# A change to a kernel

A Trainium2 kernel in raw Bass. Each change is traced through the code before it is run; then its result is given, and at the end why.

## The inputs

From the reference program:

~~~python
D_MODEL = 1024
BATCH = 1
SEQ = 512
DEPTH = 1
DEC_BATCH = 1
DEC_SEQ = 64
PAST_LEN = 512
CHUNK = 64
N_META = 16
QBLOCK = 128
EPS = 1e-6
D_SSM = 2 * D_MODEL
SSM_HEAD_DIM = 64
SSM_HEADS = D_SSM // SSM_HEAD_DIM
SSM_GROUPS = 8
SSM_HPG = SSM_HEADS // SSM_GROUPS
D_STATE = 128
CONV_W = 4
D_CONV = D_SSM + 2 * SSM_GROUPS * D_STATE
ATTN_HEADS = 16
ATTN_HEAD_DIM = 64
D_ATTN = ATTN_HEADS * ATTN_HEAD_DIM
D_FF = 2816
OFF_XBC = D_SSM
OFF_DT = OFF_XBC + D_CONV
OFF_Q = OFF_DT + SSM_HEADS
OFF_K = OFF_Q + D_ATTN
OFF_V = OFF_K + D_ATTN
OFF_F = OFF_V + D_ATTN
OFF_GS = OFF_F + ATTN_HEADS
OFF_GA = OFF_GS + D_MODEL
D_IN_PROJ = OFF_GA + D_MODEL
kernel_name = 'fox_ssd_gated_hybrid_stream'
~~~

The reference program's inputs, by name, type and shape:

~~~text
x_prompt: float32 [1, 512, 1024]
x_sample: float32 [1, 64, 1024]
cache_k: float32 [1, 1, 512, 16, 64]
cache_v: float32 [1, 1, 512, 16, 64]
cache_logf: float32 [1, 1, 512, 16]
state_ssm: float32 [1, 1, 32, 64, 128]
state_conv: float32 [1, 1, 3, 4096]
meta_tokens: float32 [16, 1024]
norm_ffn1: float32 [1, 1024]
ffn1_w_in: float32 [1, 1024, 5632]
ffn1_w_out: float32 [1, 2816, 1024]
norm_mix: float32 [1, 1024]
w_in: float32 [1, 1024, 11312]
conv_w: float32 [1, 4, 4096]
conv_b: float32 [1, 4096]
dt_bias: float32 [1, 32]
a_log: float32 [1, 32]
d_skip: float32 [1, 32]
f_bias: float32 [1, 16]
ssm_norm: float32 [1, 2048]
w_br_ssm: float32 [1, 2048, 1024]
w_br_attn: float32 [1, 1024, 1024]
w_out: float32 [1, 1024, 1024]
norm_ffn2: float32 [1, 1024]
ffn2_w_in: float32 [1, 1024, 5632]
ffn2_w_out: float32 [1, 2816, 1024]
norm_final: float32 [1024]
~~~

## The kernel

This version passes the check below. Parts that the changes do not touch are left out, as marked.

~~~python
from contextlib import ExitStack, contextmanager
import concourse.bass as bass
from concourse import mybir
F32 = mybir.dt.float32
F32R = mybir.dt.float32r
BF16 = mybir.dt.bfloat16
ALU = mybir.AluOpType
ACT = mybir.ActivationFunctionType
AX = mybir.AxisListType
P = 128
D = 1024
SAMPLE = 64
# ... lines 13 to 15 left out
TOK = SAMPLE + PROMPT
PAST = 512
KT = D // P
# ... lines 19 to 29 left out
OFF_K = OFF_Q + D
OFF_V = OFF_K + D
OFF_F = OFF_V + D
OFF_GS = OFF_F + HEADS
OFF_GA = OFF_GS + D
# ... lines 35 to 38 left out
TILES = 5
ROWS = [128, 128, 128, 128, TOK - 512]
HALF = TOK // 2
BANK = 512
PC_CONVW, PC_CONVB, PC_NORM, PC_SSMN, PC_STATE, PC_END = 0, 128, 160, 192, 208, 304
NORM_FFN1, NORM_MIX, NORM_FFN2, NORM_FINAL = range(4)
CS_ = 3
CP_ = CS_ + SAMPLE + 3
# ... lines 47 to 53 stand in the diff
DENSE = TOK - META
DENSE_ROWS = [128, 128, 128, 128, DENSE - 512]
class Count:
# ... lines 57 to 75 left out
class Duo:
    def __init__(self, ffn, q, into, part, n, fast, d, i, c):
        self.ffn, self.q, self.into, self.part, self.n, self.fast = ffn, q, into, part, n, fast
        self.d, self.i, self.c = d, i, c
        self.s, self.b = q % 2, 4 * (q % 2)
        self.last_into = into and n == PARTS[part][1] - 1
        self.nt = KT if into else PARTS[part][1]
        first = (PLAIN_IN[ffn] - 1 - q) % 2 == 0
        self.at = (2048 if first else 0) if into else (2560 if n % 2 else 0)
def duos_of(ffn):
    d, i, c, out = (FF_TILES - PLAIN_IN[0]) * ffn, FF_TILES * ffn, 0, []
    for part, (_, nt) in enumerate(PARTS):
        for into, count in ((True, nt), (False, 4)):
            for n in range(count):
                fast = into and len(out) >= PLAIN_IN[ffn]
# ... lines 91 to 100 left out
        self.duo = Count()
# ... lines 102 to 120 left out
def pieces(duos, ahead=0):
# ... lines 122 to 155 left out
    before = {6: [("rows", 1, 0)] * (g == 0)}
# ... lines 157 to 173 left out
    for at, piece in enumerate(pieces(duos)):
# ... lines 175 to 178 left out
    half = 0
# ... lines 180 to 188 left out
    at = [step[1:3] for step in order].index((0, 2))
    return [("rows", 0, 1)] + order[:at] + [("cache",)] + order[at:]
def gates_window():
    order, half = [], 0
    for at, piece in enumerate(pieces(range(DUOS, DUOS + GATE_DUOS))):
# ... lines 194 to 242 left out
    before = PAST if t == 0 else t * P - SAMPLE
# ... lines 244 to 246 left out
def fox_ssd_hybrid_kernel(nc, x_prompt, x_sample, cache_k, cache_v, cache_logf, state_ssm, state_conv,
# ... lines 248 to 253 left out
    with ctx:
        def sb(name, shape, dt=F32, scope=ctx):
            return scope.enter_context(nc.sbuf_tensor(name, shape, dt))
        def sem(name):
            return ctx.enter_context(nc.semaphore(name))
        def both(name, shape, scope=ctx):
# ... lines 260 to 278 left out
        par = sb("par", [P, PC_END])
        parh = sb("parh", [P, PC_NORM])
# ... lines 281 to 283 left out
        epsb = sb("epsb", [P, 1])
        rcol = sb("rcol", [P, 16])
        ps = ctx.enter_context(nc.psum_tensor("ps", [P, 8 * BANK], F32))
        passed, met = sem("passed"), sem("met")
        def bank(b, n, rows=P, at=0):
            return ps[0:rows, b * BANK + at:b * BANK + at + n]
# ... lines 290 to 308 left out
            F1["full"] = sb("full1", [P, 2, TOK], F32, s)
# ... lines 310 to 316 left out
        with ExitStack() as s:
            sb("xin_behind_hh", [P, (KT + 6) * TOK], F32, s)
            xin = sb("xin", [P, TILES, D], F32, s)
            prow = sb("prow", [P, 3, P], F32, s)
# ... lines 321 to 391 left out
            G2["full"] = sb("full2", [P, 2, DENSE], F32, s)
# ... lines 393 to 422 left out
        x_in = [sem("x_in0"), sem("x_in1")]
        dsk_in = sem("dsk_in")
        par_in, consts, par_T, par_ready = sem("par_in"), sem("consts"), sem("par_T"), sem("par_ready")
# ... lines 426 to 428 left out
        lin_out, act_free, dve_free = sem("lin_out"), sem("act_free"), sem("dve_free")
# ... lines 430 to 458 left out
        wh_part, wl_part, prod_done, snap_ready = sem("wh_part"), sem("wl_part"), sem("prod_done"), sem("snap_ready")
        s1_made, s2_made, s3_made, s4_made = sem("s1_made"), sem("s2_made"), sem("s3_made"), sem("s4_made")
# ... lines 461 to 466 stand in the diff
        def rows_of(w):
            return w[0].rearrange("(k p) n -> p k n", p=P)
# ... lines 469 to 479 left out
        def normed(g):
            return F1["full"][:, 1, :] if g % 2 else bank(6, TOK)
# ... lines 482 to 489 left out
        def added_by(duo, u):
            return PRIMED + base_added[duo.ffn] + KT * duo.part + 2 * duo.n + u + 1
        def place_free(duo, duos, p):
            prev = duos[duo.q - 1]
            if prev.fast:
# ... lines 495 to 510 left out
        root_rows = ps[:, 0:4 * BANK].rearrange("p (a n) -> p a n", a=4)[:, :, HALF:BANK]
        def first_half(w, j):
            return space(w, FFN_DUOS[0][0]).rearrange("p (k c) -> p k c", c=256)[:, :, j * P:(j + 1) * P]
        def turned(f):
            return (4, 6, 2)[f % 3]
        def whole(duo, slots):
# ... lines 517 to 522 stand in the diff
            st = Stream()
            def load(slot, parts):
                sp.wait_ge(split_done, st.duo(PRIMED - 1))
                for dst, src in parts:
                    sp.dma_start(dst, src).then_inc(raw_ready[slot], 16)
# ... lines 528 to 537 left out
            def ffn(e, win, wout, slots):
                for duo in FFN_DUOS[e]:
                    t0, nt = PARTS[duo.part]
                    s = slots[duo.q % 2]
                    if duo.into:
# ... lines 543 to 549 stand in the diff
                            sp.wait_ge(x_in[1], 16 * 5)
                        pair(s, win, c, FF)
                    else:
                        c, m = duo.n * 256, nt // 2
# ... lines 554 to 567 stand in the diff
                     (r(0, 0, KT, SSM_HEADS, 48), winp[:, :, OFF_F:OFF_F + HEADS])])
            def load_mid(i, n):
                if n >= DUOS:
# ... lines 571 to 597 left out
            def store_rows(to_sample, to_prompt, c, src, s):
                to_s = to_sample[0, 0].rearrange("t h d -> t (h d)")[:, bass.ds(c, 256)]
                to_p = to_prompt[0, 0].rearrange("t h d -> t (h d)")[:, bass.ds(c, 256)]
                sp.dma_start(to_s, src[0:64, 0, :]).then_inc(s, 16)
                sp.dma_start(to_p[0:64], src[64:128, 0, :]).then_inc(s, 16)
                sp.dma_start(to_p[64:448].rearrange("(t p) c -> p t c", p=P), src[:, 1:4, :]).then_inc(s, 16)
                sp.dma_start(to_p[448:528], src[0:80, 4, :]).then_inc(s, 16)
            def mid(now, steps):
                for step in flat(steps):
# ... lines 607 to 635 left out
                    elif kind == "cst":
                        sp.wait_ge(cst_ready, i * 2 + (PRIMED + g + 1))
                        for k, dst in enumerate((conv_sample[0, 0], conv_prompt[0, 0])):
                            for c0, n, off in ((0, 256, i * 512 + 256 * g), (256, P, i * 256 + (D_SSM + P * g)),
                                               (384, P, i * 256 + (D_SSM + D + P * g))):
                                sp.dma_start(dst[:, bass.ds(off, n)], cst[:, k, c0:c0 + n]).then_inc(cst_out, 16)
                    elif kind == "s4":
# ... lines 643 to 646 left out
                        for k, dst in enumerate((ssm_sample, ssm_prompt)):
                            sp.dma_start(state_rows(dst, i * 2 + g), sto[:, 2 * k:2 * k + 2, :]).then_inc(sto_out, 16)
# ... lines 649 to 657 left out
                    elif kind == "cache":
                        sp.wait_ge(act_free, i * MID_OUTS + (KT + 1 + OUT_AT[7]))
# ... lines 660 to 685 left out
            for f in range(2, KT + 1, 2):
                c = slice((f - 2) * P, f * P)
# ... lines 688 to 696 left out
        def _(pool):
# ... lines 698 to 703 left out
            pool.sem_inc(z_used, PRIMED)
            def input_first(e, G, k):
                half, m, which = G["half"], 2 * k, (NORM_FFN1, NORM_FFN2)[e]
# ... lines 707 to 716 stand in the diff
                duos = FFN_DUOS[e]
                pool.wait_ge(*((ss_ready, 2) if e else (xt_made, 4)))
                if e == 0:
                    pool.wait_ge(sq_in, TILES)
                for duo in duos:
                    if not duo.fast:
# ... lines 723 to 725 left out
                    pool.wait_ge(raw_ready[slot], raw_loads(duo, slots))
                    pool.wait_ge(wl_part, 2 * duo.d)
                    pool.tensor_tensor(G["sums"][:, 0, :].rearrange("p (k c) -> p k c", k=4), chunk(slot, 2, 1), chunk(slot, 2, 2), ALU.add)\
# ... lines 729 to 748 stand in the diff
                                    fill=-NEG, base=0, pattern=[[0, 2], [-1, P]], channel_multiplier=1))
            link(pool.memset(negmask[0:64, 0, 64:80], 0.0))
            link(pool.memset(mask01[:, :, :], 1.0))
            link(pool.affine_select(out=mask01[:, :, :], in_=mask01[:, :, :], compare_op=ALU.is_ge,
                                    fill=0.0, base=0, pattern=[[0, 2], [1, P]], channel_multiplier=-1))
            link(pool.memset(mask01[0:64, 0, 64:128], 0.0))
            link(pool.memset(scanm[:, :], 1.0))
# ... lines 756 to 762 stand in the diff
            ffn(0, F1, (0, 1))
            pool.wait_ge(dve_free, PRIMED + ADDED)
            pool.dma_start(h_spill, F1["h"][:, :, :].rearrange("p k t -> p (k t)")).then_inc(h_out, 16)
            for dst, src in ((clf[:, :, :], cache_logf[0, 0].rearrange("(a p) h -> p a h", p=P)),
# ... lines 767 to 769 left out
                pool.dma_start(dst, src).then_inc(t_in, 16)
# ... lines 771 to 776 left out
            def split_quarter(slot, c, cols, other):
# ... lines 778 to 787 left out
                k = slice(2 * c, 2 * c + 2)
# ... lines 789 to 792 left out
            def mid(now, steps):
                for step in flat(steps):
# ... lines 795 to 797 left out
                    if kind == "lin" and MID[g] == "z":
# ... lines 799 to 802 left out
                        pool.wait_ge(act_free, freed(i, step[1], t))
                        settle()
                        link(pool.tensor_scalar(zt[0:m, b, :], zt[0:m, b, :], 1.0, None, ALU.add))
                        pool.tensor_tensor(zs[0:m, g, t, :], zt[0:m, b, :], zr[0:m, b, :], ALU.mult).then_inc(z_used, 1)
# ... lines 807 to 873 left out
        def _(act):
            st = Stream()
            chain, full, roots, scaled = Count(), Count(), Count(), Count()
# ... lines 877 to 897 left out
            def square(m, to=None):
# ... lines 899 to 901 left out
                dst = G["ss"][:, :] if m == 0 else to[:, m % 2, :]
                act.activation(dst, G["h"][:, m, :], ACT.Square).then_inc(sq_ready, 1)
# ... lines 904 to 913 left out
            def gain(f):
                act.activation(weighted(f), G["h"][:, f, :], ACT.Copy,
                               scale=par[:, PC_NORM + KT * NORM_FINAL + f:PC_NORM + KT * NORM_FINAL + f + 1]).then_inc(sc_ready, 1)
            def scale_back(f):
                act.wait_ge(fin_T, PRIMED + f + 1)
                for t in range(TILES):
                    m = DENSE_ROWS[t]
                    ins = act.activation(ytok[0:m, t, f * P:(f + 1) * P], bank(2 * (f % 4), P, m, at=t * P), ACT.Copy,
                                         scale=rcol[0:m, t:t + 1])
                ins.then_inc(finb_ready, 1)
            def ffn(e, slots, b):
                last = e == 1
                half, duos = G["half"], FFN_DUOS[e]
                actb, full, hh = G["act"], G["full"], G["hh"]
# ... lines 928 to 939 left out
                def upper_plain(duo):
                    act.wait_ge(raw_ready[slots[duo.s]], raw_loads(duo, slots))
                    act.wait_ge(*space_free(duo, duos))
                    act.activation(space(wh, duo), whole(duo, slots), ACT.Copy).then_inc(hi_ready, 1)
                def snap(duo, which):
                    n, before = duo.s, duos[duo.q - 2] if duo.q > 1 else None
                    act.wait_ge(prod_done, 7 * duo.d + (1, 3, 4, 6)[which])
                    if which == 0:
# ... lines 948 to 953 left out
                    elif which == 1 and before is not None and before.into:
                        act.wait_ge(hid_ready, before.i + 1)
                    dst = (halfway(actb[:, n, :], 1, half), halfway(full[:, n, :], 2, half),
                           halfway(actb[:, n, :], 2, half), halfway(full[:, n, :], 1, half))[which]
                    act.activation(dst, bank(duo.b + (1 if which == 1 else 3), half), ACT.Copy).then_inc(snap_ready, 1)
                def silu(duo):
                    act.wait_ge(a_ready, PRIMED + duo.i + 1)
                    act.activation(actb[:, duo.s, :], actb[:, duo.s, :], ACT.Silu).then_inc(gated, 1)
                def hidden_upper(duo):
                    act.wait_ge(hid_made, duo.i + 1)
                    act.activation(hh[:, duo.n, :], full[:, duo.s, :], ACT.Copy).then_inc(hid_hi, 1)
                st.uses[slots[0]].up(len(duos) // 2 - 1)
# ... lines 966 to 971 stand in the diff
                        act.activation(sq_junk[0:ROWS[t], t % 3, :], xin[0:ROWS[t], t, :], ACT.Square, accum_out=rcol[0:ROWS[t], t:t + 1])\
                            .then_inc(sq_in, 1)
                    act.wait_ge(sq_in, TILES)
                    act.activation(rcol[:, 0:4], rcol[:, 0:4], ACT.Sqrt, scale=1.0 / D, bias=epsb[:, 0:1])
                    act.activation(rcol[0:80, 4:5], rcol[0:80, 4:5], ACT.Sqrt, scale=1.0 / D, bias=epsb[0:80, 0:1]).then_inc(col_root, 1)
                    for k in range(4):
                        input_upper(0, k)
# ... lines 979 to 984 stand in the diff
                for duo in duos:
                    q, prev = duo.q, duos[duo.q - 1] if duo.q else None
                    after = duos[q + 1] if q + 1 < len(duos) else None
                    if duo.fast:
# ... lines 989 to 992 left out
                        if after.fast:
                            upper_x(after)
                        snap(duo, 1)
                        if not after.fast:
                            upper_plain(after)
                        snap(duo, 2)
                        if after.fast:
# ... lines 1000 to 1002 left out
                    elif duo.into:
                        if q == 0 and last:
                            root(b)
                            upper_y(after)
# ... lines 1007 to 1013 stand in the diff
                        if q and after.fast:
                            upper_y(after)
                    else:
                        if duo.n == 0:
                            hidden_upper(prev)
                        if after is None:
                            if not last:
                                split(0, unit_out(duos[q - 1], 1), cols=48)
                        elif after.fast:
                            upper_x(after)
                            upper_y(after)
                        else:
                            upper_plain(after)
                        if duo.part < len(PARTS) - 1:
                            continue
                        for u in range(2):
                            m = 2 * duo.n + u
                            act.wait_ge(dve_free, added_by(duo, u))
                            if not last:
                                upper_g(xuh, m, NORM_MIX, G["h"][:, m, :])
                            square(m, full)
                            if last and m in (5, 6):
                                gain(2 * m - 10)
# ... lines 1037 to 1059 stand in the diff
            act.activation(rcol[:, 0:4], bank(7, 4, at=504), ACT.Sqrt, scale=1.0 / D, bias=epsb[:, 0:1])
            act.activation(rcol[0:80, 4:5], bank(7, 1, 80, at=508), ACT.Sqrt, scale=1.0 / D, bias=epsb[0:80, 0:1]).then_inc(root_ready, 1)
            act.wait_ge(t_pool, 1)
            act.wait_ge(t_in, 64)
            act.wait_ge(lin_out, st.out.up())
            act.activation(in_halves(tx[:, :]), halves(0, 48), ACT.Copy).then_inc(act_free, 1)
            st.act.up()
            def stage(i, n):
# ... lines 1068 to 1077 left out
                if n < JOBS:
# ... lines 1079 to 1083 left out
                    act.activation(scores(t), scores(t), ACT.Exp, scale=-1.0, bias=mx[0:m, n % 4:n % 4 + 1],
                                   accum_out=rsum[0:m, n % 4:n % 4 + 1]).then_inc(p_ready, 1)
            def mid(now, steps):
                for step in flat(steps):
# ... lines 1088 to 1092 left out
                    elif kind == "lin":
# ... lines 1094 to 1097 left out
                        if k == "z":
                            zb = (g + t) % 2
                            act.wait_ge(z_used, i * 10 + (PRIMED + 5 * g + t - 1))
                            if steps is FIRST_STEPS:
                                act.wait_ge(rs_ready, roots())
                                act.activation(zt[0:m, zb, :], bank(b, 256, m), ACT.Tanh, scale=rcol[0:m, 8 + t:9 + t])
                                act.activation(zr[0:m, zb, :], bank(b, 256, m), ACT.Copy, scale=rcol[0:m, t:t + 1]).then_inc(act_free, 1)
                            else:
                                act.activation(zt[0:m, zb, :], bank(b, 256, m), ACT.Tanh, scale=0.5)
                                act.activation(zr[0:m, zb, :], bank(b, 256, m), ACT.Copy).then_inc(act_free, 1)
                        elif k in ("x", "bc"):
# ... lines 1109 to 1114 left out
                            act.activation(xp[:, j, CP_ + HALF - SAMPLE:CW], bank(b + 1, HALF), ACT.Copy).then_inc(act_free, 1)
                        elif k == "v":
                            act.activation(vt[0:m, t, :], bank(b, 256, m), ACT.Copy).then_inc(act_free, 1)
                        elif k in ("q0", "q1"):
                            p = int(k == "q1")
                            act.activation(in_halves(qz[0:HD, 2 * p, :]), halves(b)[0:HD], ACT.Copy, scale=-SCALE)
                            act.activation(in_halves(qz[HD:P, 2 * p + 1, :]), halves(b)[HD:P], ACT.Copy, scale=-SCALE).then_inc(act_free, 1)
                        elif k == "gate":
# ... lines 1123 to 1125 left out
                            act.activation(out[:, HALF - META:], bank(b + 1, HALF), ACT.Tanh, scale=0.5).then_inc(act_free, 1)
                        else:
                            act.activation(in_halves(kT[:, t, :]), halves(b), ACT.Copy).then_inc(act_free, 1)
# ... lines 1129 to 1160 left out
                    elif kind == "tap0":
                        i, j = now + step[3], step[2]
                        act.wait_ge(hist_ready, i * 2 + (g + 1))
                        act.wait_ge(act_free, conv_in(i, g, j))
                        act.wait_ge(cv_done, i * 8 + (PRIMED + 4 * g + j - 1))
                        col = conv_tile(i, g, j)
                        act.activation(cvt[:, j % 2, :], xp[:, j, 0:CO], ACT.Identity, scale=parh[:, bass.ds(col, 1)],
                                       bias=parh[:, bass.ds(col + PC_CONVB, 1)]).then_inc(tap0_ready, 1)
# ... lines 1169 to 1180 left out
                    elif kind == "s1":
# ... lines 1182 to 1196 left out
                        act.activation(eb[0:m, :, 0:m], eb[0:m, :, 0:m], ACT.Exp, scale=-1.0).then_inc(e_ready, 1)
# ... lines 1198 to 1207 left out
                    elif kind == "s3":
                        for j, b in enumerate((6, 4)):
# ... lines 1210 to 1212 left out
                            act.activation(yT[:, j, :], bank(b, TOK), ACT.Copy,
                                           scale=par[:, bass.ds(i * 4 + (PC_SSMN + 2 * g + j), 1)]).then_inc(yT_ready, 1)
# ... lines 1215 to 1245 left out
            def x_upper(dst, k, b):
# ... lines 1247 to 1249 left out
                act.activation(dst[:, bass.ds(k, 1), 0:2 * half], G["full"][:, b:b + 1, :], ACT.Copy).then_inc(xhi_ready, 1)
            for part, dst in enumerate((xah, G["xbh"], xah)):
                act.wait_ge(lin_out, st.out())
                loads = part < 2
                with looped(act, 2, st.all() + stage, [2, 1, 1, 4, 0, 4] + [2 * loads, 2 * loads]) as i:
                    for n, s in enumerate((1, 0)):
                        split(1 - s, st.out())
                        st.duo.up()
                        for u in range(2):
# ... lines 1259 to 1263 left out
                            else:
                                act.wait_ge(dve_free, PRIMED + st.dve())
                                act.activation(dst[:, bass.ds(m, 1), 0:2 * half], G["h"][:, bass.ds(m, 1), :], ACT.Copy).then_inc(xhi_ready, 1)
# ... lines 1267 to 1283 left out
            act.activation(rcol[0:64, 4:5], bank(7, 1, 64, at=508), ACT.Sqrt, scale=1.0 / D, bias=epsb[0:64, 0:1]).then_inc(root_ready, 1)
# ... lines 1285 to 1290 left out
        def _(dve):
            st = Stream()
            chain, full, xhi, nsplit = Count(), Count(), Count(), Count()
# ... lines 1294 to 1308 left out
            def lower_g(dst, hi, m, which):
                dve.wait_ge(xhi_ready, xhi.up())
                dve.scalar_tensor_tensor(out=dst[:, m, 0:2 * half], in0=G["h"][:, m, :],
                                         scalar=par[:, PC_NORM + KT * which + m:PC_NORM + KT * which + m + 1],
                                         in1=hi[:, m, 0:2 * half].bitcast(F32), op0=ALU.mult, op1=ALU.subtract).then_inc(x_ready, 1)
# ... lines 1314 to 1334 left out
            def input_sums(e, k):
                half, which, m = G["half"], (NORM_FFN1, NORM_FFN2)[e], 2 * k + 1
                g = par[:, PC_NORM + KT * which + m:PC_NORM + KT * which + m + 1]
                gk = (G["act"], G["full"])[k // 2][:, k % 2, :]
                t = [G["xtlf"][:, k, n, :] for n in range(4)]
                dve.wait_ge(xt_first, 4 * e + k + 1)
                for n, (out, of, less) in enumerate(((t[1], 2, t[0]), (t[2], 2, halfway(gk, 2, half)), (t[3], 1, t[1]))):
                    ins = dve.scalar_tensor_tensor(out=out, in0=halfway(G["h"][:, m, :], of, half), scalar=g, in1=less,
                                                   op0=ALU.mult, op1=ALU.subtract)
                    if n == 1:
                        link(ins)
                ins.then_inc(xt_made, 1)
            def input_lower(e, k):
                dve.wait_ge(xt_hi, 4 * e + k + 1)
                dve.tensor_tensor(G["xtl"][:, k, :, :], G["xtlf"][:, k, :, :], G["xth"][:, k, :, :].bitcast(F32), ALU.subtract).then_inc(xt_ready, 1)
            def ffn(e, slots):
                last = e == 1
                half, duos = G["half"], FFN_DUOS[e]
                actb, full, hh, hl, sums = G["act"], G["full"], G["hh"], G["hl"], G["sums"]
# ... lines 1354 to 1372 left out
                def lower_plain(duo):
                    dve.wait_ge(hi_ready, nsplit.up())
                    dve.tensor_tensor(space(wl, duo), whole(duo, slots), space(wh, duo).bitcast(F32), ALU.subtract).then_inc(split_done, 1)
                def gate_a(duo):
                    a = in_halves(actb[:, duo.s, :])
                    if duo.fast:
# ... lines 1379 to 1381 left out
                        dve.tensor_tensor(a, a, rs, ALU.mult).then_inc(a_ready, 1)
                    else:
                        dve.wait_ge(lin_out, unit_out(duo, 0))
                        dve.tensor_tensor(a, halves(duo.b, half=half), rs, ALU.mult).then_inc(a_ready, 1)
                def gate_b(duo):
                    a, b = in_halves(actb[:, duo.s, :]), in_halves(full[:, duo.s, :])
                    if duo.fast:
# ... lines 1389 to 1393 left out
                        dve.tensor_tensor(b, b, a, ALU.mult).then_inc(hid_made, 1)
                    else:
                        dve.wait_ge(lin_out, unit_out(duo, 1))
                        dve.wait_ge(gated, duo.i + 1)
                        dve.tensor_tensor(b, halves(duo.b + 2, half=half), a, ALU.mult).then_inc(hid_made, 1)
                def hidden_lower(duo):
                    dve.wait_ge(hid_hi, duo.i + 1)
                    dve.tensor_tensor(hl[:, duo.n, :], full[:, duo.s, :], hh[:, duo.n, :].bitcast(F32), ALU.subtract).then_inc(hid_ready, 1)
                def add_out(duo, u):
                    hm, scaled = G["h"][:, 2 * duo.n + u, :], actb[:, u, :]
                    dve.wait_ge(lin_out, unit_out(duo, u))
                    link(dve.tensor_tensor(in_halves(scaled), halves(duo.b + 2 * u, half=half), rs, ALU.mult))
                    dve.scalar_tensor_tensor(out=hm, in0=scaled, scalar=0.5, in1=hm, op0=ALU.mult, op1=ALU.add).then_inc(dve_free, 1)
# ... lines 1407 to 1419 stand in the diff
                    lower_x(duos[1])
                for duo in duos:
                    q, prev = duo.q, duos[duo.q - 1] if duo.q else None
                    after = duos[q + 1] if q + 1 < len(duos) else None
                    if duo.fast:
# ... lines 1425 to 1427 left out
                        if after.fast:
# ... lines 1429 to 1431 left out
                        if after.fast:
                            lower_x(after)
                            sum_4(after)
                        else:
                            lower_plain(after)
                        gate_a(duo)
                        if after.fast:
                            lower_y(after)
# ... lines 1440 to 1449 stand in the diff
                            if q:
                                lower_x(after)
# ... lines 1452 to 1454 left out
                        if after.fast:
                            lower_y(after)
                    else:
# ... lines 1458 to 1460 left out
                        if after is None:
                            if not last:
                                split(0, cols=48)
                        elif after.fast:
# ... lines 1465 to 1468 left out
                        else:
                            lower_plain(after)
                        for u in range(2):
                            m = 2 * duo.n + u
                            add_out(duo, u)
                            if duo.part == len(PARTS) - 1 and m:
                                if not last:
                                    lower_g(xul, xuh, m - 1, NORM_MIX)
                                gather(m - 1, full)
                st.out.up(UNITS[e])
                if not last:
                    dve.wait_ge(dve_free, st.dve(PRIMED))
                    lower_g(xul, xuh, KT - 1, NORM_MIX)
                gather(KT - 1, full)
            roots, squares, hparts = Count(), Count(), Count()
            dve.wait_ge(consts, 1)
            G = F1
            dve.wait_ge(first_hi, 1)
            dve.tensor_tensor(first_half(wl, 0), raw[:, 0, :, 0:P], first_half(wh, 0).bitcast(F32), ALU.subtract).then_inc(first_split, 1)
            dve.wait_ge(par_ready, 1)
            for m in range(KT):
                dve.wait_ge(act_free, m + 1)
                lower_g(xal, xah, m, NORM_FFN1)
                if m == 4:
# ... lines 1493 to 1500 stand in the diff
            dve.wait_ge(root_ready, roots.up())
            dve.reciprocal(rcol[:, 0:4], rcol[:, 0:4])
            link(dve.reciprocal(rcol[0:80, 4:5], rcol[0:80, 4:5]))
            dve.tensor_scalar(rcol[:, 8:12], rcol[:, 0:4], 0.5, None, ALU.mult)
            dve.tensor_scalar(rcol[0:80, 12:13], rcol[0:80, 4:5], 0.5, None, ALU.mult).then_inc(rs_ready, 1)
# ... lines 1506 to 1509 left out
            def stage(i, n):
                k = n - 2
                if k >= 0:
# ... lines 1513 to 1516 left out
                    dve.tensor_scalar(otok[0:m, t, HD * hh:HD * hh + HD], bank(7, HD, m, at=256),
                                      rinv[0:m, k % 4:k % 4 + 1], None, ALU.mult).then_inc(o_ready, 1)
                if n < JOBS:
# ... lines 1520 to 1529 left out
                    dve.tensor_tensor_reduce(out=scores(t), in0=bank(4, w, m, at=BANK - before), in1=bs, scale=1.0, scalar=LEAST,
                                             op0=ALU.add, op1=ALU.min, accum_out=mx[0:m, n % 4:n % 4 + 1]).then_inc(s_free, 1)
            def mid(now, steps):
                for step in flat(steps):
# ... lines 1534 to 1536 left out
                    elif kind == "norm":
                        if g < KT:
# ... lines 1539 to 1541 left out
                            dve.tensor_tensor(normed(g), F1["h"][:, g, :], bank(4, TOK), ALU.mult).then_inc(sc_ready, 1)
                        if g:
                            k = g - 1
                            dve.wait_ge(xhi_ready, xhi.up())
                            dve.scalar_tensor_tensor(out=xal[:, k, :], in0=normed(k),
                                                     scalar=par[:, PC_NORM + KT * NORM_MIX + k:PC_NORM + KT * NORM_MIX + k + 1],
                                                     in1=xah[:, k, :].bitcast(F32), op0=ALU.mult, op1=ALU.subtract).then_inc(x_ready, 1)
                    elif kind == "t1":
                        dve.wait_ge(act_free, KT + 1)
# ... lines 1551 to 1564 left out
                    elif kind == "t3":
# ... lines 1566 to 1569 left out
                        dve.tensor_tensor(tstack[64:96, :], tdec[:, :], tx[0:32, :], ALU.mult).then_inc(t_dve, 1)
# ... lines 1571 to 1615 left out
                    elif kind == "s1b":
# ... lines 1617 to 1619 left out
                        dve.tensor_tensor(cbm[0:m, 0:m], bank(5, m, m), mask01[0:m, min(t, 1), 0:m], ALU.mult).then_inc(cbm_ready, 1)
# ... lines 1621 to 1623 left out
                        dve.tensor_tensor(mb[0:m, tau % 2, :, 0:m], eb[0:m, :, 0:m],
                                          cbm[0:m, 0:m].unsqueeze(1).to_broadcast([m, 4, m]), ALU.mult).then_inc(m_ready, 1)
                    elif kind == "s2":
# ... lines 1627 to 1657 left out
                        dve.scalar_tensor_tensor(out=yg[0:m, t, :], in0=y1[0:m, :], scalar=0.5, in1=zs[0:m, g, t, :],
                                                 op0=ALU.mult, op1=ALU.mult).then_inc(yg_ready, 1)
# ... lines 1660 to 1684 left out
            G = G2
            dve.wait_ge(split_done, PRIMED + SPLITS_MIX + 4 * DUOS + GATE_DUOS)
            dve.wait_ge(act_free, KT + 1 + 4 * MID_OUTS + GATE_OUTS)
# ... lines 1688 to 1731 left out
            dve.reciprocal(rcol[0:64, 4:5], rcol[0:64, 4:5]).then_inc(rs_ready, 1)
            dve.wait_ge(rs_ready, roots())
            for f in BY_DVE:
# ... lines 1735 to 1738 left out
                dve.tensor_scalar(ytok[0:64, 4, f * P:(f + 1) * P], pv[0:64, 4, :], rcol[0:64, 4:5], None, ALU.mult).then_inc(fin_ready, 1)
        @block.tensor
        def _(pe):
            st = Stream()
            xr, full, hid, roots = Count(), Count(), Count(), Count()
# ... lines 1744 to 1782 left out
            def ffn(e, G, sums, opening=lambda at: None, closing=None):
# ... lines 1784 to 1786 left out
                def operand(name, k, low):
                    if name[0] == "B":
                        return halfway((xh, xl)[low][:, 2 * k + int(name[1]) - 1, :], int(name[2]), half)
# ... lines 1790 to 1795 stand in the diff
                        pe.wait_ge(dve_free, added_by(before, 1))
                    elif before.fast:
# ... lines 1798 to 1802 left out
                def fast(duo):
# ... lines 1804 to 1819 left out
                def root_out():
                    pe.wait_ge(col_ready, 1)
                    for t in range(TILES):
                        m, to = ROWS[t], (t, half) if t < 4 else (0, half + P)
                        ins = pe.matmul(bank(to[0], m, at=to[1]), rcol[0:m, t:t + 1].to_broadcast([m, P]), ident[0:m, 0:m], start=True, stop=True)
                    ins.then_inc(row_T, 1)
                for duo in duos:
                    if duo.fast:
                        fast(duo)
# ... lines 1829 to 1834 left out
                    for u in range(2):
# ... lines 1836 to 1838 left out
                        if duo.into:
                            sum_at = n_at if duo.q == q_at and u == u_at else None
                            unit(0, u, xh, xl, KT, duo.b + 2 * u, tiles_after=xr() - KT if duo.q == u == 0 else None, at=duo.at,
                                 part_done=u == 1 and duos[duo.q + 1].fast, between=opening if duo.q == u == 0 else lambda now: (sum_squares(b) if e else root_out()) if now == sum_at else None)
                            continue
                        if m == KT - 1 and duo.part == len(PARTS) - 1 and closing is not None:
# ... lines 1845 to 1851 left out
            def turn(out, in_):
                k = in_.shape[0]
# ... lines 1854 to 1863 stand in the diff
                if f >= 3:
                    pe.wait_ge(act_free, f - 2)
                for t in range(TILES):
                    ins = turn(bank(turned(f), ROWS[t], at=t * P), xin[0:ROWS[t], t, f * P:(f + 1) * P])
                ins.then_inc(lin_out, 1)
            def opening(at):
                if at % 3 == 2 and at // 3 + 3 < KT:
# ... lines 1871 to 1876 stand in the diff
            feature_tile(2)
            xr.up(KT)
# ... lines 1879 to 1892 left out
            def give(i, k):
# ... lines 1894 to 1898 left out
                for b in range(nb):
                    c = slice(HD * hh, HD * hh + HD)
# ... lines 1901 to 1920 left out
            def turn_probs(i, k):
# ... lines 1922 to 1929 left out
                for b in range(key_blocks(t)):
                    kw = P if b < 4 or t == 0 else ROWS[4]
                    src = p0[:, b * P:b * P + P] if t == 0 else pp[0:m, t % 2, b * P:b * P + kw]
# ... lines 1933 to 1944 left out
            def mid(i, steps):
                for step in steps:
# ... lines 1947 to 1949 left out
                    elif kind == "lin":
# ... lines 1951 to 1958 left out
                        if n == 0 and t == 0:
                            pe.wait_ge(act_free, st.act(-1))
                        elif steps is FIRST_STEPS and (n, t) in ((0, 3), (1, 0)):
                            pe.wait_ge(act_free, st.act(-3))
                        else:
                            pe.wait_ge(act_free, st.act(-1))
# ... lines 1965 to 1993 left out
                    elif kind == "prep":
# ... lines 1995 to 1999 left out
                        turn(bank(6, P, at=P), sraw[:, 1, :]).then_inc(sraw_T, 1)
                    elif kind == "cst":
                        pe.wait_ge(act_free, conv_in(i, g, 3))
# ... lines 2003 to 2060 left out
                    elif kind == "enter":
                        pe.wait_ge(act_free, i * MID_OUTS + (KT + 1 + MID_OUTS))
# ... lines 2063 to 2089 left out
            pe.wait_ge(act_free, st.act())
# ... lines 2091 to 2146 left out
~~~

## The check

Each version is built for the chip and then run in the instruction-level simulator with its race detector on. The run must end, and the outputs must be finite and agree with the reference within bounds. A version can fail by a data race, a semaphore race, a deadlock, NaN or inf, wrong values, a read of memory that it has not written, or a refusal by the build. The simulator fills memory that was never written with NaN and refuses most reads of bytes that still belong to an earlier tile. The race detector takes semaphore waits and drains, with what follows from them, as order. Queue order serves between TensorE's matmuls and transposes, except in the row-tile case below; on another engine it does not order a compute instruction's write after an earlier compute instruction's read, whatever the distance. It also counts as data races, when nothing orders them, two engines on one PSUM bank and 32-partition quadrant, reads included; two matmuls from different row tiles of one tiling mode into one bank and quadrant; and two Pool instructions in which different Q7 cores both read or both write the same 16 partitions, the cores being counted from each operand's start partition. A wait on an engine's compute instruction covers its earlier compute instructions. Most reads of SBUF or PSUM bytes last written under another tensor's name are refused, padding included.

## Change 1, to the kernel above

~~~diff
--- before.py
+++ after.py
@@ -47,7 +47,7 @@
 CW = CP_ + PROMPT
 CO = CW - 3
 CHUNKS = [(0, 64), (64, 128), (128, 256), (256, 384), (384, 512), (512, TOK)]
-PARTS = [(0, 6), (6, 6), (12, 6), (18, 4)]
+PARTS = [(0, 4), (4, 6), (10, 6), (16, 6)]
 PLAIN_IN = (3, 1)
 FF_TILES = FF // P
 KEPT = [(0, SAMPLE), (SAMPLE + META, TOK)]
@@ -461,6 +461,7 @@
         c_done, hid_made, hid_hi, hid_ready = sem("c_done"), sem("hid_made"), sem("hid_hi"), sem("hid_ready")
         gk_ready, xt_first, xt_made = sem("gk_ready"), sem("xt_first"), sem("xt_made")
         xt_hi, xt_ready = sem("xt_hi"), sem("xt_ready")
+        conv_in_rows, conv_T = sem("conv_in_rows"), sem("conv_T")
         first_in, first_hi, first_split, space_part = sem("first_in"), sem("first_hi"), sem("first_split"), sem("space_part")
         sq_in, col_root, col_ready, row_T, row_ready = sem("sq_in"), sem("col_root"), sem("col_ready"), sem("row_T"), sem("row_ready")
         fin_T, fin_ready, y_out = sem("fin_T"), sem("fin_ready"), sem("y_out")
@@ -517,6 +518,11 @@
             return raw[:, slots[duo.s], 0:duo.nt, :].rearrange("p k c -> p (k c)")
         SPLITS_MIX = len(FFN_DUOS[0]) + 2
         USES = [(0, 0), (19 + 1 + 20 + 4 + 2 + 4 + 2, 19 + 20 + 4 + 2 + 4 + 2)]
+        def input_half(n):
+            c = slice(n * D // 2, (n + 1) * D // 2)
+            return ((xin[:, 1:4, c], x_prompt[0, 48:432, c].rearrange("(t p) c -> p t c", p=P)),
+                    (xin[0:80, 4, c], x_prompt[0, 432:512, c]), (xin[0:64, 0, c], x_sample[0, :, c]),
+                    (xin[80:128, 0, c], x_prompt[0, 0:48, c]), (xin[64:80, 0, c], meta_tokens[:, c]))
         block = ctx.enter_context(nc.Block())
         @block.sync
         def _(sp):
@@ -543,7 +549,11 @@
                         c = (t0 + duo.n) * P
                         if e == 0 and duo.q == 0:
                             sp.dma_start(r(s, 0, KT, 0, P), win[:, :, c:c + P]).then_inc(first_in, 16)
+                            for dst, part in input_half(1):
+                                sp.dma_start(dst, part).then_inc(x_in[1], 16)
                             load(s, [(r(s, 0, 4, P, 256), win[:, 0:4, c + FF:c + FF + P]), (r(s, 4, KT, P, 256), win[:, 4:KT, c + FF:c + FF + P])])
+                            sp.dma_start(prow[:, 0, :], conv_w[0].rearrange("j (t c) -> (j t) c", c=P)).then_inc(conv_in_rows, 16)
+                            sp.dma_start(prow[0:96, 2, :], state_conv[0, 0].rearrange("r (t c) -> (r t) c", c=P)).then_inc(conv_in_rows, 16)
                             continue
                         if e == 0 and duo.q == 1:
                             sp.dma_start(dsk[:, :], d_skip[0:1, :].to_broadcast([P, SSM_HEADS])).then_inc(dsk_in, 16)
@@ -554,14 +564,12 @@
                         load(s, [(r(s, 0, m, 0, 256), wout[:, t0:t0 + m, bass.ds(c, 256)]),
                                  (r(s, m, nt, 0, 256), wout[:, t0 + m:t0 + nt, bass.ds(c, 256)])])
             for dst, src in (
-                    (prow[:, 0, :], conv_w[0].rearrange("j (t c) -> (j t) c", c=P)),
-                    (prow[0:32, 1, :], conv_b[0].rearrange("(t c) -> t c", c=P)),
                     (prow[32:40, 1, :], norm_ffn1[0].rearrange("(t c) -> t c", c=P)),
                     (prow[40:48, 1, :], norm_mix[0].rearrange("(t c) -> t c", c=P)),
                     (prow[48:56, 1, :], norm_ffn2[0].rearrange("(t c) -> t c", c=P)),
                     (prow[56:64, 1, :], norm_final.rearrange("(t c) -> t c", c=P)),
                     (prow[64:80, 1, :], ssm_norm[0].rearrange("(t c) -> t c", c=P)),
-                    (prow[0:96, 2, :], state_conv[0, 0].rearrange("r (t c) -> (r t) c", c=P))):
+                    (prow[0:32, 1, :], conv_b[0].rearrange("(t c) -> t c", c=P))):
                 sp.dma_start(dst, src).then_inc(par_in, 16)
             ffn(0, win1, wout1, (0, 1))
             load(0, [(r(0, 0, KT, 0, SSM_HEADS), winp[:, :, OFF_DT:OFF_DT + SSM_HEADS]),
@@ -707,10 +715,8 @@
                 gk = (G["act"], G["full"])[k // 2][:, k % 2, :]
                 if e:
                     pool.wait_ge(dve_free, PRIMED + base_added[1] - KT + m + 1)
-                else:
-                    pool.wait_ge(act_free, m + 1)
-                pool.tensor_scalar(gk, G["h"][:, m, :], par[:, PC_NORM + KT * which + m:PC_NORM + KT * which + m + 1], None, ALU.mult)\
-                    .then_inc(gk_ready, 1)
+                    pool.tensor_scalar(gk, G["h"][:, m, :], par[:, PC_NORM + KT * which + m:PC_NORM + KT * which + m + 1], None, ALU.mult)\
+                        .then_inc(gk_ready, 1)
                 pool.wait_ge(gk_ready, 4 * e + k + 1)
                 pool.tensor_tensor(G["xtlf"][:, k, 0, :], halfway(gk, 2, half), halfway(gk, 1, half), ALU.subtract).then_inc(xt_first, 1)
             def ffn(e, G, slots):
@@ -729,20 +735,11 @@
                         .then_inc(s1_made, 1)
                     pool.wait_ge(s2_made, duo.d + 1)
                     pool.tensor_tensor(chunk(slot, 2, 1), chunk(slot, 1, 1), chunk(slot, 2, 1), ALU.subtract).then_inc(s3_made, 1)
-            def input_half(n):
-                c = slice(n * D // 2, (n + 1) * D // 2)
-                for dst, src in ((xin[0:64, 0, c], x_sample[0, :, c]), (xin[64:80, 0, c], meta_tokens[:, c]),
-                                 (xin[80:128, 0, c], x_prompt[0, 0:48, c]),
-                                 (xin[:, 1:4, c], x_prompt[0, 48:432, c].rearrange("(t p) c -> p t c", p=P)),
-                                 (xin[0:80, 4, c], x_prompt[0, 432:512, c])):
-                    pool.dma_start(dst, src).then_inc(x_in[n], 16)
-            input_half(0)
             link(pool.memset(ident[:, :], 0.0))
             link(pool.affine_select(out=ident[:, :], in_=ident[:, :], compare_op=ALU.not_equal, fill=1.0,
                                     base=0, pattern=[[-1, P]], channel_multiplier=1))
             pool.memset(epsb[:, :], EPS)
             pool.memset(ones[:, :], 1.0).then_inc(consts, 1)
-            input_half(1)
             pool.tensor_copy(identb[:, :], ident[:, :])
             link(pool.memset(negmask[:, :, :], 0.0))
             link(pool.affine_select(out=negmask[:, :, :], in_=negmask[:, :, :], compare_op=ALU.is_ge,
@@ -756,7 +753,6 @@
             for c0, _ in CHUNKS:
                 pool.memset(scanm[0:32, c0:c0 + 1], 0.0)
             pool.memset(scanm[32:48, 64:65], 0.0).then_inc(consts, 1)
-            pool.wait_ge(par_ready, 1)
             pool.wait_ge(consts, 2)
             for k in range(4):
                 input_first(0, F1, k)
@@ -966,6 +962,9 @@
                 st.uses[slots[1]].up(len(duos) // 2)
                 if not last:
                     upper_plain(duos[1])
+                    for k in range(4):
+                        gain_1 = par[:, PC_NORM + KT * NORM_FFN1 + 2 * k:PC_NORM + KT * NORM_FFN1 + 2 * k + 1]
+                        act.activation((actb, full)[k // 2][:, k % 2, :], G["h"][:, 2 * k, :], ACT.Copy, scale=gain_1).then_inc(gk_ready, 1)
                     for t in range(TILES):
                         if t > 2:
                             act.wait_ge(sq_in, t - 2)
@@ -979,6 +978,7 @@
                     act.wait_ge(row_T, 1)
                     act.activation(G["rs"][:, 0:512].rearrange("p (a n) -> p a n", a=4), root_rows[:, :, 0:P], ACT.Copy)
                     act.activation(G["rs"][:, 512:TOK], bank(0, TOK - 512, at=half + P), ACT.Copy).then_inc(row_ready, 1)
+                    upper_plain(duos[2])
                 else:
                     input_upper(1, 3)
                     upper_x(duos[1])
@@ -1007,7 +1007,7 @@
                         if q:
                             if after.fast:
                                 upper_x(after)
-                            else:
+                            elif last:
                                 upper_plain(after)
                             hidden_upper(prev)
                         silu(duo)
@@ -1037,23 +1037,30 @@
                                 gain(2 * m - 9)
                 st.dve.up(ADDED)
                 st.out.up(UNITS[e])
+            for dst, part in input_half(0):
+                act.dma_start(dst, part).then_inc(x_in[0], 16)
             G = F1
             act.wait_ge(consts, 1)
+            act.activation(rcol[:, 15:16], epsb[:, 0:1], ACT.Copy)
+            act.wait_ge(par_T, 1)
+            act.activation(par[:, PC_CONVB:PC_STATE], bank(3, 80), ACT.Copy).then_inc(par_ready, 1)
             act.wait_ge(first_in, 16)
             act.activation(first_half(wh, 0), raw[:, 0, :, 0:P], ACT.Copy).then_inc(first_hi, 1)
-            act.wait_ge(par_T, 1)
-            act.activation(par[:, :], bank(3, PC_END), ACT.Copy).then_inc(par_ready, 1)
             act.wait_ge(par_ready, 1)
-            act.mul(parh[:, :], par[:, 0:PC_NORM], 0.5).then_inc(par_ready, 1)
             for f in range(KT):
                 act.wait_ge(lin_out, f + 1)
                 upper_g(xah, f, NORM_FFN1, bank(turned(f), TOK))
                 act.activation(G["h"][:, f, :], bank(turned(f), TOK), ACT.Copy).then_inc(act_free, 1)
-                if f == 3:
+                if f == 4:
                     act.wait_ge(raw_ready[0], 32)
                     st.uses[0].up()
                     act.activation(first_half(wh, 1), raw[:, 0, :, P:256], ACT.Copy).then_inc(hi_ready, 1)
             act.wait_ge(act_free, KT)
+            act.wait_ge(conv_T, 1)
+            act.activation(par[:, 0:PC_CONVB], bank(5, P, at=HALF), ACT.Copy)
+            act.activation(par[:, PC_STATE:PC_END], bank(4, 96, at=HALF), ACT.Copy).then_inc(par_ready, 1)
+            act.wait_ge(par_ready, 2)
+            act.mul(parh[:, :], par[:, 0:PC_NORM], 0.5).then_inc(par_ready, 1)
             ffn(0, (0, 1), 0)
             split(1, st.out())
             act.wait_ge(ss_summed, roots.up())
@@ -1407,13 +1414,13 @@
                     st.dve.up()
                 if not last:
                     lower_plain(duos[1])
-                    input_sums(0, 2)
-                    input_sums(0, 3)
+                    for k in range(4):
+                        input_sums(0, k)
                     dve.wait_ge(col_root, 1)
                     link(dve.reciprocal(rcol[:, 0:4], rcol[:, 0:4]))
                     dve.reciprocal(rcol[0:80, 4:5], rcol[0:80, 4:5]).then_inc(col_ready, 1)
-                    for k in range(4):
-                        input_lower(0, k)
+                    input_lower(0, 0)
+                    input_lower(0, 1)
                     dve.wait_ge(row_ready, 1)
                 else:
                     input_lower(1, 3)
@@ -1440,10 +1447,13 @@
                     elif duo.into:
                         if q == 0 and last:
                             inverse()
+                        if q and not after.fast:
+                            lower_plain(after)
                         if q:
                             gate_b(prev)
-                            if not after.fast:
-                                lower_plain(after)
+                        if q == 1 and not last:
+                            input_lower(0, 2)
+                            input_lower(0, 3)
                         if after.fast:
                             sum_2(after)
                             sum_4(after)
@@ -1493,8 +1503,6 @@
                     dve.wait_ge(hi_ready, nsplit.up())
                     dve.tensor_tensor(first_half(wl, 1), raw[:, 0, :, P:256], first_half(wh, 1).bitcast(F32), ALU.subtract)\
                         .then_inc(split_done, 1)
-                if m in (3, 5):
-                    input_sums(0, (m - 3) // 2)
             ffn(0, (0, 1))
             split(1)
             st.out.up()
@@ -1790,6 +1798,8 @@
                     return (G["xth"], G["xtl"])[low][:, k, int(name[1]) - 1, :]
                 def banks_free(duo):
                     before = duos[duo.q - 2] if duo.q > 1 else None
+                    if duo.q == 1 and not e:
+                        pe.wait_ge(par_ready, 2)
                     if before is None:
                         pe.wait_ge(dve_free, PRIMED + base_added[e] - (2 if e and duo.q == 0 else 0))
                     elif not before.into:
@@ -1854,10 +1864,8 @@
                 return pe.transpose(out, in_, ident[0:k, 0:k])
             G = F1
             pe.wait_ge(consts, 1)
-            pe.wait_ge(par_in, 16 * 8)
-            turn(bank(3, P), prow[:, 0, :])
-            turn(bank(3, 80, at=P), prow[0:80, 1, :])
-            turn(bank(3, 96, at=208), prow[0:96, 2, :]).then_inc(par_T, 1)
+            pe.wait_ge(par_in, 16 * 6)
+            turn(bank(3, 80), prow[0:80, 1, :]).then_inc(par_T, 1)
             def feature_tile(f):
                 if f % 4 == 0:
                     pe.wait_ge(x_in[f // 4], 16 * 5)
@@ -1871,6 +1879,9 @@
                     feature_tile(at // 3 + 3)
                 if at == 3 * KT - 1:
                     pe.wait_ge(act_free, KT)
+                    pe.wait_ge(conv_in_rows, 32)
+                    turn(bank(5, P, at=HALF), prow[:, 0, :])
+                    turn(bank(4, 96, at=HALF), prow[0:96, 2, :]).then_inc(conv_T, 1)
             feature_tile(0)
             feature_tile(1)
             pe.wait_ge(par_ready, 1)
~~~

### Trace

1. The hunks, in order.
- `PARTS` becomes 4, 6, 6, 6 tiles (was 6, 6, 6, 4).
- New semaphores `conv_in_rows` and `conv_T`.
- `input_half` becomes a shared list. SP issues half 1 (`x_in[1]`) and ACT issues half 0 (`x_in[0]`).
- SP loads `prow[:,0]` and `prow[0:96,2]` under `conv_in_rows`. `par_in` keeps six DMAs.
- For e=0, `gk` (in `act`/`full`) moves from Pool to ACT. Pool loses its `par_ready` wait.
- ACT issues `upper_plain(duos[2])` before the duo loop.
- `par` is filled in two stages, from bank 3, then from banks 5 and 4 at column 296. `parh` follows. A one-column copy goes to `rcol[:,15:16]`.
- DVE moves `input_sums`, `input_lower` 2 and 3, and `lower_plain(duos[2])`.
- PE: one early transpose, two late ones, and a `par_ready` 2 wait before duo 1.

2. `PARTS`: starts 0, 4, 10, 16 and sizes 4+6+6+6 = 22 = 2816/128. The duos are still 22 into + 16 out = 38. Part 0 has q=0..3 into and 4..7 out, then part 1 starts at q=8. For e=0, q=0,1,2 are plain and q=3 is fast, giving 19 fast ones, which matches `FF_TILES - PLAIN_IN[0]`. A fast run of length one goes through `if not after.fast: upper_plain(after)` on ACT and `lower_plain(after)` on DVE, once each. The last out duo has nt=6 at 2560, covering 2560..4096 with 1536 elements, as middle parts already did. `split(0, ..., cols=48)` waits for `duos[q-1]`, the user of the area at 0; its destination is in a left-out line. Slots of `hh`/`hl` reach index 5, as before.

3. Could something have used tiles 4 and 5 of the last part's `hh`/`hl` or weight space, free under the old sizes? `gain` writes `weighted(f)` for f=0..3 at m=5 and 6 of the second ffn, while an out duo may still be read. The definition of `weighted` is left out. Four feature tiles would not fit in two spare `hh` slots, so that alias is unlikely, but the printed code does not settle other places.

4. Input DMAs: `feature_tile(f)` waits `x_in[f // 4]` for 80, and each half sends five DMAs of 16. SP sends half 1 before its own wait `sp.wait_ge(x_in[1], 16 * 5)`, and nothing in those DMAs waits. The Trainium skill (DMA page) makes only the full count meaningful when DMAs share a semaphore. Every wait here is on the full total: 80, 96 for `par_in` (six DMAs), and 32 for `conv_in_rows` (two DMAs). Closed.

5. First `par` stage: `turn(bank(3, 80), prow[0:80, 1, :])` writes 80 columns, and ACT copies them to 128..208, which is `PC_CONVB:PC_STATE`. Rows 0..31 are conv_b at 128, row 32 lands at 160 = `PC_NORM`, row 64 at 192 = `PC_SSMN`. All 80 rows are loaded by the six DMAs. Tile 2 spans 592 columns from bank 2 and so reaches bank 3 columns 0..79. `pe.wait_ge(par_ready, 1)` stands before `feature_tile(2)`, and that increment is on the copy reading bank 3. Closed. The copy into `rcol[:,15:16]` reads `epsb` after `consts` 1, whose increment follows that memset; no printed line uses column 15.

6. Second stage: at `at == 23` PE waits `act_free` 8 and `conv_in_rows` 32, then writes bank 5 columns 296..423 and bank 4 columns 296..391. Do ACT reads collide? Banks 4/5 held tiles 0, 3 and 6, all read before `act_free` 8. Unit 0 of duo 0 accumulates in banks 0 and 1, so no open group loses its bits. ACT waits `conv_T` 1 and reads both banks. The next PE writer of banks 4..7 is duo 1 (b=4), and `banks_free` now waits `par_ready` 2, the increment on the second of those copies, which covers the first. The call of `banks_free` for a plain duo is in a left-out line, though it is where the dve_free waits live.

7. `par_ready` values: 1, 2, then 3 on the `parh` multiply. That multiply waits 2, so its reads of columns 0..159 are ordered. A left-out wait for 2 that meant `parh` would be weaker than before; the printed `parh` reader is `tap0`, far later on ACT, behind many ACT increments that come back through other engines. DVE's `lower_g` reads columns from 160 while ACT writes 0..127 and 208..303. These are disjoint.

8. `prow` now lives until `conv_T`. What could overwrite it? It lies behind `xin`, after (KT+6)*TOK of padding. Before `conv_T`, ACT writes `h` and `xah` and DVE `xal`. The padding's name and size place `h` (8) and `hh` (6) before `xin`. `act`, `full`, `xtlf` and `sq_junk` are written only after ACT's `conv_T` wait, since Pool now starts from `gk_ready`. The placement of `xah`/`xal` is left out.

9. `gk`: ACT reads `h` after `act_free` 8 and `par` after `par_ready` 2. Tiles k=0,1 go to `act`, 2,3 to `full`, matching the readers. `gk_ready` reaches 4. Pool waits k+1, then writes `xtlf` n=0; DVE waits `xt_first` k+1. In e=1 Pool adds 5..8 after having itself waited for 4, so two incrementers are ordered. Pool's later `par` read is covered through `gk_ready`. Gate writes into `act`/`full` come after DVE's `row_ready` wait, which follows `row_T`, `col_ready` and so all `input_sums` reads. Pool's reads are covered by `xt_first`.

10. Does the chain stall? ACT: upper_plain(1), four `gk`, squares, `col_root`, `input_upper`, wait `row_T`, rows, upper_plain(2). DVE: lower_plain(1), four sums (needing ACT and Pool), wait `col_root`, `col_ready`, lower 0 and 1, wait `row_ready`. PE reaches `root_out` in duo 0 or 1: the old code also made duo 2's split follow the row chain, because `silu(duo 0)` preceded it. upper_plain(2) needs duo 0's products and raw slot 0 reloaded after `split_done` of duo 0, and neither needs a gate. No cycle.

11. Split pairing: ACT `hi_ready` order is first half 1, duo 1, duo 2. DVE takes them in that order, duo 2 at q=1 before `gate_b(prev)`. ACT's loop skips its plain call when not last. At q=2, after is fast. For e=1 no plain into duo has q>0. So duo 2 is split exactly once. Moving ACT's half-split to f=4 meets DVE at m=4, both after tile 4.

12. Late `input_lower(0, 2)` and `(0, 3)`: they read `xtlf`/`xth` after `xt_hi` 3 and 4, and ACT has produced these before upper_plain(2). `xt_ready` reaches 4 before DVE's work on duo 3. Pool could already fill `sums` after `xt_made` 4, and it could before, while ACT was still reading `xtlf`, so those two do not alias. Whether `hl` slot 0 shares bytes with `xtlf` is left out.

13. Weighing: no printed line gives a fault. The riskiest new access is the late transpose pair in banks 4 and 5, closed by `act_free` 8 before and `par_ready` 2 after. What remains are unseen aliases (`weighted`, `prow`, `xtlf`), which would show as a data race. The forecast is a pass.

Verdict before the run: it passes the check (chance of passing: 77 in 100).

### Result

The version passed the check.

## Why change 1 passed

A near version failed with a data race:

~~~text
PsumBankConflict: PSUM bank conflict (core 0): Activation READ(ps) and the earlier PE WRITE(ps) both use PSUM bank 5, partitions 0-31, and nothing orders them: the earlier instruction is PE instruction #192 and engine Activation is only synchronized with PE instructions through #182.
Prior Instruction I-10320 :  PE Matmult out=[dt.float32@ps_set+2560:[[4096, 128], [1, 296]]] in=[dt.float32r@xah_set+4440:[[4736, 128], [1, 296]], dt.float32r@wl_set+1792:[[4096, 128], [1, 128]]] start_tensor_calc=False stop_tensor_calc=True tile_size=(128, 128) tile_position=(0, 0)  update:S[lin_out]++1
[cut]
~~~

From that version to this one:

~~~diff
--- before.py
+++ after.py
@@ -979,9 +979,4 @@
                     act.activation(G["rs"][:, 0:512].rearrange("p (a n) -> p a n", a=4), root_rows[:, :, 0:P], ACT.Copy)
                     act.activation(G["rs"][:, 512:TOK], bank(0, TOK - 512, at=half + P), ACT.Copy).then_inc(row_ready, 1)
-                    act.wait_ge(conv_T, 1)
-                    act.activation(par[:, 0:PC_CONVB], bank(5, P, at=half), ACT.Copy)
-                    act.activation(par[:, PC_STATE:PC_END], bank(4, 96, at=half), ACT.Copy).then_inc(par_ready, 1)
-                    act.wait_ge(par_ready, 2)
-                    act.mul(parh[:, :], par[:, 0:PC_NORM], 0.5).then_inc(par_ready, 1)
                     upper_plain(duos[2])
                 else:
@@ -1062,4 +1057,9 @@
                     act.activation(first_half(wh, 1), raw[:, 0, :, P:256], ACT.Copy).then_inc(hi_ready, 1)
             act.wait_ge(act_free, KT)
+            act.wait_ge(conv_T, 1)
+            act.activation(par[:, 0:PC_CONVB], bank(5, P, at=HALF), ACT.Copy)
+            act.activation(par[:, PC_STATE:PC_END], bank(4, 96, at=HALF), ACT.Copy).then_inc(par_ready, 1)
+            act.wait_ge(par_ready, 2)
+            act.mul(parh[:, :], par[:, 0:PC_NORM], 0.5).then_inc(par_ready, 1)
             ffn(0, (0, 1), 0)
             split(1, st.out())
@@ -1799,4 +1799,6 @@
                 def banks_free(duo):
                     before = duos[duo.q - 2] if duo.q > 1 else None
+                    if duo.q == 1 and not e:
+                        pe.wait_ge(par_ready, 2)
                     if before is None:
                         pe.wait_ge(dve_free, PRIMED + base_added[e] - (2 if e and duo.q == 0 else 0))
~~~

The place that could most easily have broken is the late fill of `par`. PE turns `prow` into banks 5 and 4 at column 296 (`HALF` = 592/2). ACT copies them out, while PE moves on to duo 1, whose `b = 4` puts its units in banks 4 to 7. In this version both copies stand right after `act.wait_ge(conv_T, 1)`, before `ffn(0, (0, 1), 0)`. The second copy increments `par_ready` to 2, and `if duo.q == 1 and not e: pe.wait_ge(par_ready, 2)` holds duo 1 back.

The near version lacked both the early place and the wait. Its copies, also right after a `conv_T` wait, stood inside `ffn` after the `row_ready` increment, and `banks_free` had no such wait. Its message names a PE matmul at element 2560 = 5·512, 296 columns wide, against an ACT read of `ps` in bank 5, with ACT synchronized with PE only through #182 while the write is #192. The ACT instruction is cut off; it is likely `act.activation(par[:, 0:PC_CONVB], bank(5, P, at=half), ACT.Copy)`. That read covers columns 296 to 423 and the matmul 0 to 295, so the columns are disjoint.

The deciding rule is in the PSUM skill page and the message alike: two engines on one bank and quadrant must be ordered, whatever the columns. On a chip, near version or this one: not run.

The trace in hindsight. The forecast was right. Step 6 decided it: it found duo 1 to be the next PE writer of banks 4 to 7 and closed it with the `par_ready` 2 wait, the wait whose absence goes with the near version's message. Step 6 rested on the left-out call of `banks_free` for plain duos. Step 3 guessed at the definition of `weighted`, step 8 left the placement of `xah` and `xal` open, and step 12 that of `hl` against `xtlf`, inferring from the earlier order that `sums` and `xtlf` are apart. The pass settles these for the simulator only.

To carry over. When a change parks a transpose in unused columns of a PSUM bank that a later matmul will use, find that bank's next TensorE writer and check that it waits for the other engine's read, since disjoint columns of one bank and quadrant still collide.
